# Start-up path: splitting and reordering the constants load, and re-placing the tile transposes among the first strip's matmuls

A Trainium2 kernel in raw Bass, reviewed for correctness before it was run.

## The reference

~~~python
import jax, jax.numpy as jnp
from jax import lax
import numpy as np
D_MODEL = 1024
BATCH = 1
SEQ = 512
DEPTH = 1
DEC_BATCH = 1
DEC_SEQ = 256
PAST_LEN = 128
A_GROUPS = 8
A_WIDTH = 512
A_CHUNK = 128
A_GROUP_DIM = A_WIDTH // A_GROUPS
HG_HEADS = 8
HG_DK = 128
HG_DV = 128
HG_WIDTH = HG_HEADS * HG_DK
HG_CHUNK = 32
N_IN = 2 * A_WIDTH + 5 * HG_WIDTH + 2 * D_MODEL
N_EXPERTS = 64
TOP_K = 6
N_GROUPS = 8
TOPK_GROUPS = 4
EXPERT_DIM = 256
SHARED_DIM = 256
ROUTED_SCALE = 2.5
MOE_BLOCK = 128
ALPHA = (2.0 * DEPTH) ** 0.25
BETA = (8.0 * DEPTH) ** -0.25
LN_EPS = 1e-5
RMS_EPS = 1e-6
kernel_name = "hybrid_gmlp_hgrn2_moe_encoder"
def layer_norm(x, g, b):
    xf = x.astype(jnp.float32)
    mu = xf.mean(-1, keepdims=True)
    var = jnp.square(xf - mu).mean(-1, keepdims=True)
    return ((xf - mu) * lax.rsqrt(var + LN_EPS) * g + b).astype(x.dtype)
def split_in(h):
    sizes = (A_WIDTH, A_WIDTH, HG_WIDTH, HG_WIDTH, HG_WIDTH, HG_WIDTH, HG_WIDTH, D_MODEL, D_MODEL)
    cuts = [int(c) for c in np.cumsum(sizes)[:-1]]
    return jnp.split(h, cuts, axis=-1)
def gmlp_branch(u, v, ln_g, ln_b, ws, sb):
    u = jax.nn.gelu(u)
    v = layer_norm(jax.nn.gelu(v), ln_g, ln_b)
    B, S, _ = v.shape
    vc = v.reshape(B, S // A_CHUNK, A_CHUNK, A_GROUPS, A_GROUP_DIM)
    mixed = jnp.einsum('gts,bnsgc->bntgc', ws, vc) + sb[:, :, None]
    return u * mixed.reshape(B, S, A_WIDTH)
def hgrn2_scan(q, k, logf, v):
    B, S, H, DK = q.shape
    DV = v.shape[-1]
    n = S // HG_CHUNK
    def chunks(t):
        return t.reshape(B, n, HG_CHUNK, H, t.shape[-1]).transpose(1, 0, 3, 2, 4)
    tri = jnp.tril(jnp.ones((HG_CHUNK, HG_CHUNK), dtype=bool))
    def step(state, inp):
        qc, kc, gc, vc = inp
        b = jnp.cumsum(gc, axis=2)
        diff = b[:, :, :, None, :] - b[:, :, None, :, :]
        dec = jnp.where(tri[:, :, None], jnp.exp(jnp.minimum(diff, 0.0)), 0.0)
        scores = jnp.einsum('bhtk,bhsk,bhtsk->bhts', qc, kc, dec)
        o = (jnp.einsum('bhts,bhsv->bhtv', scores, vc)
             + jnp.einsum('bhtk,bhkv->bhtv', qc * jnp.exp(b), state))
        b_last = b[:, :, -1:, :]
        state = (jnp.exp(b_last[:, :, 0, :, None]) * state
                 + jnp.einsum('bhsk,bhsv->bhkv', kc * jnp.exp(b_last - b), vc))
        return state, o
    init = jnp.zeros((B, H, DK, DV), jnp.float32)
    _, o = lax.scan(step, init, (chunks(q), chunks(k), chunks(logf), chunks(v)))
    return o.transpose(1, 0, 3, 2, 4).reshape(B, S, H, DV)
def hgrn2_branch(q, f_fwd, f_bwd, i_in, g_out, lb, norm_g):
    B, S, _ = q.shape
    f32 = jnp.float32
    def heads(t):
        return t.astype(f32).reshape(B, S, HG_HEADS, HG_DK)
    qh = heads(jax.nn.silu(q))
    vh = heads(i_in)
    def gates(fpre, lb_dir):
        f = lb_dir + (1.0 - lb_dir) * jax.nn.sigmoid(fpre.astype(f32))
        return heads(1.0 - f), heads(jnp.log(f))
    kf, gf = gates(f_fwd, lb[0])
    kb, gb = gates(f_bwd, lb[1])
    o_f = hgrn2_scan(qh, kf, gf, vh)
    o_b = jnp.flip(hgrn2_scan(jnp.flip(qh, 1), jnp.flip(kb, 1), jnp.flip(gb, 1), jnp.flip(vh, 1)), 1)
    o = o_f + o_b
    o = o * lax.rsqrt(jnp.mean(jnp.square(o), -1, keepdims=True) + RMS_EPS)
    o = o.reshape(B, S, HG_WIDTH) * norm_g * jax.nn.silu(g_out.astype(f32))
    return o.astype(q.dtype)
def moe_ffn(x, w_router, router_bias, w_e_gate, w_e_up, w_e_down, w_sh_gate, w_sh_up, w_sh_down):
    B, S, D = x.shape
    f32 = jnp.float32
    xt = x.reshape(-1, D)
    T = xt.shape[0]
    scores = jax.nn.sigmoid((xt @ w_router).astype(f32))
    biased = scores + router_bias.astype(f32)
    grp_score = lax.top_k(biased.reshape(T, N_GROUPS, N_EXPERTS // N_GROUPS), 2)[0].sum(-1)
    _, grp_idx = lax.top_k(grp_score, TOPK_GROUPS)
    grp_mask = jnp.any(grp_idx[..., None] == jnp.arange(N_GROUPS), axis=1)
    allowed = jnp.where(jnp.repeat(grp_mask, N_EXPERTS // N_GROUPS, axis=1), biased, -jnp.inf)
    _, idx = lax.top_k(allowed, TOP_K)
    w = jnp.take_along_axis(scores, idx, axis=1)
    w = w / w.sum(-1, keepdims=True) * ROUTED_SCALE
    TK = T * TOP_K
    flat_e = idx.reshape(-1).astype(jnp.int32)
    order = jnp.argsort(flat_e)
    sorted_e = flat_e[order]
    tok = (order // TOP_K).astype(jnp.int32)
    gate = w.reshape(-1)[order]
    counts = jnp.bincount(flat_e, length=N_EXPERTS).astype(jnp.int32)
    padded = (counts + MOE_BLOCK - 1) // MOE_BLOCK * MOE_BLOCK
    pad_end = jnp.cumsum(padded)
    pad_start = pad_end - padded
    start = jnp.cumsum(counts) - counts
    dest = pad_start[sorted_e] + jnp.arange(TK, dtype=jnp.int32) - start[sorted_e]
    n_blocks = -(-TK // MOE_BLOCK) + N_EXPERTS
    P = n_blocks * MOE_BLOCK
    buf_tok = jnp.full((P,), T, jnp.int32).at[dest].set(tok)
    buf_gate = jnp.zeros((P,), f32).at[dest].set(gate)
    blk_exp = jnp.minimum(jnp.searchsorted(pad_end, jnp.arange(n_blocks, dtype=jnp.int32) * MOE_BLOCK, side='right'), N_EXPERTS - 1)
    x_pad = jnp.concatenate([xt, jnp.zeros((1, D), xt.dtype)], axis=0)
    def run_block(args):
        t_idx, g, e = args
        xb = x_pad[t_idx]
        hb = jax.nn.silu(xb @ w_e_gate[e]) * (xb @ w_e_up[e])
        return (hb @ w_e_down[e]).astype(f32) * g[:, None]
    yb = lax.map(run_block, (buf_tok.reshape(n_blocks, MOE_BLOCK), buf_gate.reshape(n_blocks, MOE_BLOCK), blk_exp))
    routed = jnp.zeros((T + 1, D), f32).at[buf_tok].add(yb.reshape(P, D))[:T]
    shared = (jax.nn.silu(xt @ w_sh_gate) * (xt @ w_sh_up)) @ w_sh_down
    return (routed + shared.astype(f32)).astype(x.dtype).reshape(B, S, D)
def encoder_layer(x, lb, w_in, a_ln_g, a_ln_b, a_ws, a_sb, hg_norm_g, w_pa, w_pb, w_o,
                  ln1_g, ln1_b, w_router, router_bias, w_e_gate, w_e_up, w_e_down,
                  w_sh_gate, w_sh_up, w_sh_down, ln2_g, ln2_b):
    h = x @ w_in
    u_a, v_a, q, f_fwd, f_bwd, i_in, g_out, gate_a, gate_b = split_in(h)
    a = gmlp_branch(u_a, v_a, a_ln_g, a_ln_b, a_ws, a_sb) @ w_pa
    r = hgrn2_branch(q, f_fwd, f_bwd, i_in, g_out, lb, hg_norm_g) @ w_pb
    mixed = jax.nn.sigmoid(gate_a) * a + jax.nn.sigmoid(gate_b) * r
    x = layer_norm(ALPHA * x + mixed @ w_o, ln1_g, ln1_b)
    y = moe_ffn(x, w_router, router_bias, w_e_gate, w_e_up, w_e_down, w_sh_gate, w_sh_up, w_sh_down)
    return layer_norm(ALPHA * x + y, ln2_g, ln2_b)
def encode(x, p):
    (ln_in_g, ln_in_b, w_in, a_ln_g, a_ln_b, a_ws, a_sb, hg_lb_logits, hg_norm_g, w_pa, w_pb, w_o,
     ln1_g, ln1_b, w_router, router_bias, w_e_gate, w_e_up, w_e_down, w_sh_gate, w_sh_up, w_sh_down,
     ln2_g, ln2_b) = p
    x = layer_norm(x, ln_in_g, ln_in_b)
    lb_all = jnp.cumsum(jax.nn.softmax(hg_lb_logits.astype(jnp.float32), axis=1), axis=1)
    for l in range(DEPTH):
        x = encoder_layer(x, lb_all[:, l], w_in[l], a_ln_g[l], a_ln_b[l], a_ws[l], a_sb[l], hg_norm_g[l],
                          w_pa[l], w_pb[l], w_o[l], ln1_g[l], ln1_b[l], w_router[l], router_bias[l],
                          w_e_gate[l], w_e_up[l], w_e_down[l], w_sh_gate[l], w_sh_up[l], w_sh_down[l],
                          ln2_g[l], ln2_b[l])
    return x
def setup_inputs(seed: int = 0) -> dict:
    key = jax.random.key(seed)
    ks = iter(jax.random.split(key, 40))
    nrm = lambda shape, s: jax.random.normal(next(ks), shape, jnp.float32) * s
    gain = lambda shape: 1.0 + nrm(shape, 0.02)
    L, D, E = DEPTH, D_MODEL, N_EXPERTS
    return {
        "x_prompt": nrm((BATCH, SEQ, D), 1.0),
        "x_sample": nrm((DEC_BATCH, DEC_SEQ, D), 1.0),
        "ln_in_g": gain((D,)),
        "ln_in_b": nrm((D,), 0.02),
        "w_in": nrm((L, D, N_IN), D ** -0.5),
        "a_ln_g": gain((L, A_WIDTH)),
        "a_ln_b": nrm((L, A_WIDTH), 0.02),
        "a_ws": nrm((L, A_GROUPS, A_CHUNK, A_CHUNK), A_CHUNK ** -0.5),
        "a_sb": gain((L, A_CHUNK, A_GROUPS)),
        "hg_lb_logits": nrm((2, L + 1, HG_WIDTH), 0.5),
        "hg_norm_g": gain((L, HG_WIDTH)),
        "w_pa": nrm((L, A_WIDTH, D), A_WIDTH ** -0.5 * BETA),
        "w_pb": nrm((L, HG_WIDTH, D), HG_WIDTH ** -0.5 * BETA),
        "w_o": nrm((L, D, D), D ** -0.5 * BETA),
        "ln1_g": gain((L, D)),
        "ln1_b": nrm((L, D), 0.02),
        "w_router": nrm((L, D, E), D ** -0.5),
        "router_bias": nrm((L, E), 0.01),
        "w_e_gate": nrm((L, E, D, EXPERT_DIM), D ** -0.5),
        "w_e_up": nrm((L, E, D, EXPERT_DIM), D ** -0.5),
        "w_e_down": nrm((L, E, EXPERT_DIM, D), EXPERT_DIM ** -0.5 * BETA),
        "w_sh_gate": nrm((L, D, SHARED_DIM), D ** -0.5),
        "w_sh_up": nrm((L, D, SHARED_DIM), D ** -0.5),
        "w_sh_down": nrm((L, SHARED_DIM, D), SHARED_DIM ** -0.5 * BETA),
        "ln2_g": gain((L, D)),
        "ln2_b": nrm((L, D), 0.02),
    }
def reference(x_prompt, x_sample, ln_in_g, ln_in_b, w_in, a_ln_g, a_ln_b, a_ws, a_sb, hg_lb_logits,
              hg_norm_g, w_pa, w_pb, w_o, ln1_g, ln1_b, w_router, router_bias, w_e_gate, w_e_up,
              w_e_down, w_sh_gate, w_sh_up, w_sh_down, ln2_g, ln2_b):
    params = (ln_in_g, ln_in_b, w_in, a_ln_g, a_ln_b, a_ws, a_sb, hg_lb_logits, hg_norm_g, w_pa, w_pb, w_o,
              ln1_g, ln1_b, w_router, router_bias, w_e_gate, w_e_up, w_e_down, w_sh_gate, w_sh_up,
              w_sh_down, ln2_g, ln2_b)
    y_prompt = encode(x_prompt, params)
    y_sample = encode(x_sample, params)
    return (y_prompt, y_sample)
_drawn_inputs = setup_inputs
def setup_inputs(seed=0):
    import zlib
    import numpy as np
    out = dict(_drawn_inputs(seed))
    spreads = {}
    factors = {'a_ln_g': 3.808,
     'a_ln_b': 4.451,
     'a_sb': 3.509,
     'hg_lb_logits': 2.811,
     'hg_norm_g': 4.383,
     'ln2_g': 2.851,
     'ln2_b': 2.806}
    for name, (base, spread) in spreads.items():
        noise = np.random.default_rng([zlib.crc32(name.encode()), seed]).standard_normal(out[name].shape)
        drawn = base * np.exp(spread * noise) if base else spread * noise
        out[name] = __import__('jax').numpy.asarray(drawn.astype(out[name].dtype))
    for name, factor in factors.items():
        out[name] = (out[name] * factor).astype(out[name].dtype)
    return out
~~~

## The kernel before

This version passed the check below.

Parts that the change does not touch are left out, as marked.

~~~python
from contextlib import ExitStack
import numpy as np
import concourse.bass as bass
import concourse.mybir as mybir
F32 = mybir.dt.float32
I32 = mybir.dt.int32
U32 = mybir.dt.uint32
ALU = mybir.AluOpType
ACT = mybir.ActivationFunctionType
AX = mybir.AxisListType
P = 128
D = 1024
SEQ, DEC_SEQ = 512, 256
T = SEQ + DEC_SEQ
NT = T // P
NTP = SEQ // P
KC = D // P
HALF = T // 2
AW = 512
AG = 8
AGD = AW // AG
H = 8
DK = 128
LEVELS = 7
HB = P // 2
QB = P // 4
NEAR = 5
E = 64
EG = 8
TOPK = 6
TOPG = 4
F = 256
KSTRIDE = 8
UNIT = 32
UNITS = P // UNIT
# ... lines 36 to 42 left out
ROOMS = rooms()
TURN = ranks_in_turn()
STARTS = [sum(ROOMS[r] for r in TURN[:j]) for j in range(E + 1)]
NR = -(-STARTS[E] // UNITS)
ODD = NR % 2
# ... lines 48 to 55 left out
NREST = most_rest_blocks()
NCOL = NR + NREST + 1
STORES = 16 * ((NR - ODD) // 2)
GATHERS = STORES + 16
NB = 6
EW = 6 * D
SCALE = 2.5
ALPHA = 2.0 ** 0.25
LN_EPS = 1e-5
RMS_EPS = 1e-6
BIG = 1e30
NOWHERE = 1 << 20
C_U, C_V, C_Q, C_FF, C_FB, C_I, C_G, C_GA, C_GB = 0, 512, 1024, 2048, 3072, 4096, 5120, 6144, 7168
K_IDENT = 0
K_ONES = K_IDENT + P
K_TRI = K_ONES + P
K_IOTA = K_TRI + P
K_MASK = K_IOTA + P
K_IOTAP = K_MASK + (NEAR + 1) * QB
K_RANK = K_IOTAP + 1
K_START = K_RANK + 1
K_ROOM = K_START + 1
K_DST = K_ROOM + 1
NCONST = K_DST + NT * TOPK
FILLS = 11
USES = 6
PRE = 5 * NT
PARTS = 6 * KC
POST = PRE + 6 * H + NT
BESIDE = (0, 7, 11, 16, 22, 27, 33, 38, 44, 46, 48)
FWD_TILES = (0, 1, 2, 4)
BWD_TILES = (3, 2, 1, 5)
def constants():
    c = np.zeros((P, NCONST), np.float32)
    p = np.arange(P)
    c[:, K_IDENT:K_IDENT + P] = np.eye(P)
    c[:, K_ONES:K_ONES + P] = 1.0
    c[:, K_TRI:K_TRI + P] = p[:, None] < p[None, :]
    c[:, K_IOTA:K_IOTA + P] = p[None, :]
# ... lines 95 to 132 left out
def build(nc, d):
    with ExitStack() as ctx:
        def sb(name, words, dt=F32):
            return ctx.enter_context(nc.sbuf_tensor(name, [P, words], dt))
        def ps(name, words):
            return ctx.enter_context(nc.psum_tensor(name, [P, words], F32))
        def sem(name):
            return ctx.enter_context(nc.semaphore(name))
        con = sb("con", NCONST)
        rA = sb("rA", KC * T)
        rB = sb("rB", KC * T)
# ... lines 144 to 163 left out
        nbi = sb("nbi", 8, I32)
        ident = con[:, K_IDENT:K_IDENT + P]
        ones = con[:, K_ONES:K_ONES + P]
        tri = con[:, K_TRI:K_TRI + P]
        iota = con[:, K_IOTA:K_IOTA + P]
        def slabs(ap, c):
            return ap.rearrange("p (c n) -> p c n", c=c)
# ... lines 171 to 199 left out
        OFF = {"q": 3 * T, "P": 4 * T, "k": 6 * T, "S": 8 * T, "Q0": 10 * T, "Q1": 11 * T,
# ... lines 201 to 211 left out
        NK = NT * TOPK
# ... lines 213 to 234 left out
        OH = P + 2 * NCOL
        OH_FLIGHT = 2 * D // OH
# ... lines 237 to 256 left out
        hT = [slabs(rows[:, (4 + n) * F:(5 + n) * F], 2) for n in range(2)]
        sh_hT = [slabs(r, 2) for r in (rows[:, 4 * F:5 * F], rows[:, 5 * F:6 * F], *(
            aTr[:, 2 * D + n * F:2 * D + (n + 1) * F] for n in range(4)))]
        tblg = rows[:, 6 * F:6 * F + P]
        tbld = rows[:, 6 * F + P:6 * F + 2 * P]
        tbldi = rows[:, 6 * F + 2 * P:6 * F + 3 * P].bitcast(I32)
        tblti = rows[:, 6 * F + 3 * P:6 * F + 4 * P].bitcast(I32)
        tokcol, dstcol, gcol = nbi[:, 4:5], nbi[:, 5:6], nbi[:, 6:7].bitcast(F32)
        pg = ps("pg", 1024)
        pA = ps("pA", 1024)
        pB = ps("pB", 1024)
        pX = ps("pX", 1024)
        pair = [pA, pB]
        pairY = [pB, pX]
        sh_out = [pX[:, 0:512], pB[:, 0:512]]
        gu = [pA[:, n * 512:(n + 1) * 512] for n in range(2)]
        hTp = [slabs(pX[:, n * 512:n * 512 + F], 2) for n in range(2)]
        def logits_at(i):
            return pX[0:E, 0:P] if i < NT - 2 else pA[0:E, (i - NT + 2) * P:(i - NT + 3) * P]
        def turned_logits_at(i):
            return pX[:, 512:512 + E] if i < NT - 2 else pA[:, 512 + (i - NT + 2) * E:512 + (i - NT + 3) * E]
        def big_bank(fill):
            return (pg, pX)[(fill // 2) % 2 if fill < 4 else 0][:, (fill % 2) * 512:(fill % 2) * 512 + 512]
        s_con = sem("constants_loaded")
        s_x = [sem(f"x_loaded{i}") for i in range(NT)]
        s_rows = sem("ln_rows_loaded")
        s_aln = sem("gmlp_ln_rows_loaded")
        s_ln1 = sem("ln1_rows_loaded")
        s_ln2 = sem("ln2_rows_loaded")
        s_misc = sem("small_params_loaded")
        dve = sem("dve_chain")
        pool = sem("pool_chain")
        var_ready = sem("variance_ready")
        std_ready = sem("std_ready")
        x1_ready = sem("x1_ready")
        x1_stored = sem("x1_stored")
        t_filled = sem("transposes_in_psum")
        t_evicted = sem("transposes_in_sbuf")
        s_strip = [sem(f"strip_loaded{n}") for n in range(2)]
        s_hw = [sem(f"column_weights_loaded{m}") for m in range(3)]
        g_filled = sem("product_in_psum")
        g_evicted = sem("product_in_sbuf")
        v_normed = sem("gmlp_v_normed")
        ws_filled = sem("ws_transposed")
        ws_evicted = sem("ws_in_sbuf")
        mix_filled = sem("mix_in_psum")
        a_ready = sem("gmlp_a_ready")
        lb_filled = sem("lb_logits_transposed")
        lb_sub = sem("lb_logits_centred")
        lb_exp = sem("lb_exp_ready")
        cur_taken = sem("gates_taken")
        diag_ready = sem("diag_ready")
        lvl_ready = sem("level_ready")
        ke_ready = sem("k_decayed_ready")
        st_ready = sem("states_ready")
        hg_filled = sem("recurrence_in_psum")
        hg_used = sem("recurrence_psum_used")
        ke_evicted = sem("k_transposed_in_sbuf")
        far_taken = sem("far_scores_in_sbuf")
        mid_taken = sem("middle_scores_in_sbuf")
        near_taken = sem("near_scores_in_sbuf")
        o_evicted = sem("o_in_sbuf")
        s_cleared = sem("suffix_products_cleared")
        s_gstrip = sem("g_strip_loaded")
        r_done = sem("r_ready")
        rt_evicted = sem("rT_in_sbuf")
        rt_filled = sem("rT_in_psum")
        s_pa = sem("w_pa_loaded")
        s_pb = sem("w_pb_loaded")
        pa_filled = sem("a_projected")
        pb_filled = sem("r_projected")
        pa_taken = sem("a_projection_taken")
        pb_taken = sem("r_projection_taken")
        m_ready = sem("mixed_ready")
        s_wo = sem("w_o_loaded")
        of_filled = sem("out_projection_in_psum")
        z_taken = sem("out_projection_taken")
        x2_ready = sem("x2_ready")
        x2_stored = sem("x2_stored")
        x2t_filled = sem("x2T_in_psum")
        x2t_evicted = sem("x2T_in_sbuf")
        s_wr = sem("router_loaded")
        s_wsh = sem("shared_expert_loaded")
        lg_filled = sem("logits_in_psum")
        lg_evicted = sem("logits_in_sbuf")
        lgt_filled = sem("logits_token_major")
        sc_ready = sem("scores_ready")
        before_ready = sem("selections_before_ready")
        sel_ready = sem("selection_ready")
        pos_filled = sem("positions_in_psum")
        oh_ready = sem("slot_onehots_ready")
        ohp_ready = sem("place_onehots_ready")
        low_ready = sem("slots_ready")
        oh_used = sem("slot_onehots_used")
        key_ready = sem("experts_compared")
        rank_filled = sem("expert_ranks_in_psum")
        match_ready = sem("expert_turns_ready")
        room_filled = sem("expert_rooms_in_psum")
        blk_ready = sem("turn_column_ready")
        blk_filled = sem("turn_row_in_psum")
        blki_ready = sem("turns_ready")
        rest_ready = sem("rest_column_ready")
        rest_filled = sem("rest_row_in_psum")
        resti_ready = sem("rest_experts_ready")
        tb_ready = sem("tables_ready")
        sh_gu = sem("shared_gate_up_in_psum")
        sh_silu = sem("shared_silu_ready")
        sh_h = sem("shared_hidden_ready")
        sh_ht = sem("shared_hiddenT_in_psum")
        sh_hte = sem("shared_hiddenT_ready")
        sh_y = sem("shared_down_in_psum")
        sh_acc = sem("shared_added")
        acc_ready = sem("residual_scaled")
        s_wgu = [sem(f"w_gate_up_loaded{n}") for n in range(NB)]
        s_wd = [sem(f"w_down_loaded{n}") for n in range(NB)]
        gu_filled = sem("gate_up_in_psum")
        silu_ready = sem("silu_ready")
        h_ready = sem("hidden_ready")
        ht_filled = sem("hiddenT_in_psum")
        ht_ready = sem("hiddenT_ready")
        y_filled = sem("down_in_psum")
        rest_free = sem("rest_weights_used")
        y_ready = sem("y_ready")
        gc_ready = sem("gate_column_ready")
        xg_loaded = [sem(f"rows_gathered{n}") for n in range(2)]
        xt_filled = sem("gathered_T_in_psum")
        xt_ready = sem("gathered_T_ready")
        y_stored = [sem(f"y_scattered{n}") for n in range(2)]
        s_yb = [[sem(f"routed_rows_loaded{n}_{m}") for m in range(2)] for n in range(NB - 1)]
        mean_ready = sem("row_means_ready")
        yb_used = sem("last_routed_rows_added")
        sum_filled = sem("routed_rows_summed")
        sum_taken = sem("routed_sums_taken")
        out_ready = sem("out_ready")
        out_stored = sem("out_stored")
        block = ctx.enter_context(nc.Block())
        @block.sync
        def _(sp):
            w_in = d["w_in"].rearrange("(p c) n -> p c n", c=KC)
            sp.dma_start(x_in[:, 0, :], d["x_prompt"][0:P, :]).then_inc(s_x[0], 16)
            sp.dma_start(con[:, :], d["consts"]).then_inc(s_con, 16)
            sp.dma_start(rows[:, 0:D], d["ln_in_g"].to_broadcast([P, D])).then_inc(s_rows, 16)
            sp.dma_start(rows[:, D:], d["ln_in_b"].to_broadcast([P, D])).then_inc(s_rows, 16)
            def load_x(i):
                src = d["x_prompt"][i * P:(i + 1) * P, :] if i < NTP else \
                    d["x_sample"][(i - NTP) * P:(i - NTP + 1) * P, :]
                sp.dma_start(x_in[:, i, :], src).then_inc(s_x[i], 16)
            load_x(1)
            for n, c0 in enumerate((C_U, C_V, C_I, C_I + 512, C_G)):
                if n >= 2:
                    sp.wait_ge(g_filled, NT * (n - 1))
                sp.dma_start(strip[n % 2], w_in[:, :, c0:c0 + 512]).then_inc(s_strip[n % 2], 16)
                if n == 0:
                    for i in range(2, NT):
                        load_x(i)
                    sp.dma_start(ws_sb, d["a_ws"].rearrange("g t s -> t g s")).then_inc(s_misc, 16)
                    sp.dma_start(sbt[:, :], d["a_sb"]).then_inc(s_misc, 16)
                    sp.dma_start(nrow, d["hg_norm_g"].to_broadcast([P, D])).then_inc(s_misc, 16)
                    sp.dma_start(lbraw[0:4 * H, :], d["hg_lb_logits"].rearrange(
                        "a l (h k) -> (a l h) k", h=H)).then_inc(s_misc, 16)
            sp.wait_ge(x1_ready, NT)
            for i in range(NT):
                sp.dma_start(d["x1_dram"][i * P:(i + 1) * P, :], x_in[:, i, :]).then_inc(x1_stored, 16)
            sp.dma_start(rows[:, 0:AW], d["a_ln_g"].to_broadcast([P, AW])).then_inc(s_aln, 16)
            sp.dma_start(rows[:, AW:2 * AW], d["a_ln_b"].to_broadcast([P, AW])).then_inc(s_aln, 16)
            for m, c0 in enumerate((C_Q, C_FF, C_FB)):
                sp.dma_start(hw3[m], w_in[:, :, c0:c0 + DK]).then_inc(s_hw[m], 16)
            sp.wait_ge(v_normed, 1)
            for m in range(2):
                sp.dma_start(g_strip[m], w_in[:, 4 * m:4 * m + 4, C_G + 512:C_G + D]).then_inc(s_gstrip, 16)
            with sp.Fori(1, H) as h:
                for m, c0 in enumerate((C_Q, C_FF, C_FB)):
                    sp.wait_ge(g_filled, PRE + 2 * (m + 1) + (h - 1) * 6)
                    sp.dma_start(hw3[m], w_in[:, :, bass.ds(c0 + h * DK, DK)]).then_inc(s_hw[m], 16)
            for m, c0 in enumerate((C_GA, C_GB)):
                sp.wait_ge(g_filled, PRE + 6 * H - 4 + 2 * m)
                sp.dma_start(hw3[m], w_in[:, :, c0:c0 + P]).then_inc(s_hw[m], 16)
            with sp.Fori(1, KC) as f:
                for m, c0 in enumerate((C_GA, C_GB)):
                    sp.wait_ge(g_filled, POST + 2 * (m + 1) + (f - 1) * 4)
                    sp.dma_start(hw3[m], w_in[:, :, bass.ds(c0 + f * P, P)]).then_inc(s_hw[m], 16)
            w_pa = d["w_pa"].rearrange("(p c) n -> p c n", c=4)
            w_pb = d["w_pb"].rearrange("(p c) n -> p c n", c=KC)
            sp.wait_ge(g_filled, POST + 4 * KC)
            sp.dma_start(hw3[0][:, 0:4, :], w_pa[:, :, 0:P]).then_inc(s_pa, 16)
            sp.dma_start(hw3[1], w_pb[:, :, 0:P]).then_inc(s_pb, 16)
            with sp.Fori(1, KC) as f:
                sp.wait_ge(pa_filled, f)
                sp.dma_start(hw3[0][:, 0:4, :], w_pa[:, :, bass.ds(f * P, P)]).then_inc(s_pa, 16)
                sp.wait_ge(pb_filled, f)
                sp.dma_start(hw3[1], w_pb[:, :, bass.ds(f * P, P)]).then_inc(s_pb, 16)
            sp.wait_ge(rt_filled, NT)
            sp.dma_start(wo_sb, d["w_o"].rearrange("(c p) n -> p c n", p=P)).then_inc(s_wo, 16)
            sp.dma_start(wsh[:, :, 0:F], d["w_sh_gate"].rearrange("(p c) n -> p c n", c=KC)).then_inc(s_wsh, 16)
            sp.dma_start(wsh[:, :, F:], d["w_sh_up"].rearrange("(p c) n -> p c n", c=KC)).then_inc(s_wsh, 16)
            sp.dma_start(rows[:, 0:D], d["ln1_g"].to_broadcast([P, D])).then_inc(s_ln1, 16)
            sp.dma_start(rows[:, D:], d["ln1_b"].to_broadcast([P, D])).then_inc(s_ln1, 16)
            sp.dma_start(wr_sb, d["w_router"].rearrange("(p c) n -> p c n", c=KC)).then_inc(s_wr, 16)
            sp.dma_start(bias[:, :], d["router_bias"].to_broadcast([P, E])).then_inc(s_wr, 16)
            sp.wait_ge(pa_filled, KC)
            sp.dma_start(wsh_d, d["w_sh_down"].rearrange("(j p) n -> p j n", p=P)).then_inc(s_wsh, 16)
            sp.wait_ge(m_ready, KC)
            sp.wait_ge(x1_stored, 16 * NT)
            for i in range(NT):
                sp.dma_start(x1_back[:, i, :], d["x1_dram"][i * P:(i + 1) * P, :]).then_inc(s_x[i], 16)
            for i in range(NT):
                sp.wait_ge(x2_ready, i + 1)
                sp.dma_start(d["x2_dram"][i * P:(i + 1) * P, :], x2[:, i, :]).then_inc(x2_stored, 16)
            def load_gate_up(e, n):
                sp.dma_start(gate_up[n], d["w_e_gate_up"][bass.ds(e, 1), :, :].rearrange("e p n -> (e p) n")).then_inc(s_wgu[n], 16)
            def load_down(e, n):
                sp.dma_start(down_rows[n], d["w_e_down"][bass.ds(e, 1), :, :].rearrange("e p n -> (e p) n")).then_inc(s_wd[n], 16)
            def expert_in_turn(j):
                return sp.value_load(blki[0:1, j:j + 1], min_val=0, max_val=E - 1)
            sp.wait_ge(blki_ready, 1)
            sp.wait_ge(of_filled, NT)
            for j in range(NB):
                if j == 2:
                    sp.wait_ge(x2_stored, 16 * NT)
                    sp.wait_ge(x2t_filled, NT)
                    sp.wait_ge(acc_ready, NT)
                if j == 3:
                    sp.wait_ge(oh_ready, 1)
                if j == 4:
                    sp.wait_ge(sh_gu, NT)
                e = expert_in_turn(j)
                load_gate_up(e, j)
                load_down(e, j)
            for t in range(NR):
                for j in range(E - NB):
                    if last_round(j) == t:
                        sp.wait_ge(gu_filled, t + 1)
                        load_gate_up(expert_in_turn(j + NB), j % NB)
                for j in range(E - NB):
                    if last_round(j) == t - 1:
                        sp.wait_ge(y_filled, t)
                        load_down(expert_in_turn(j + NB), j % NB)
            more = E % NB
            sp.wait_ge(resti_ready, 1)
            nrest = sp.value_load(nbi[0:1, 0:1], min_val=1, max_val=NREST)
            with sp.Fori(0, nrest) as r:
                e = sp.value_load(resti[0:1, bass.ds(r, 1)], min_val=0, max_val=E - 1)
                sp.wait_ge(rest_free, r + 1)
                load_gate_up(e, more)
                load_down(e, more)
            rest_stores = sp.value_load(nbi[0:1, 1:2], min_val=STORES + 16, max_val=STORES + 16 * NREST)
            rest_gathers = sp.value_load(nbi[0:1, 2:3], min_val=GATHERS + 16, max_val=GATHERS + 16 * NREST)
            sp.wait_ge(y_filled, NR)
            sp.dma_start(ln2[:, 0:D], d["ln2_g"].to_broadcast([P, D])).then_inc(s_ln2, 16)
            sp.dma_start(ln2[:, D:2 * D], d["ln2_b"].to_broadcast([P, D])).then_inc(s_ln2, 16)
            sp.wait_ge(y_stored[1 - ODD], 16 * ((NR + 1 - (1 - ODD)) // 2))
            sp.wait_ge(y_stored[ODD], rest_stores)
            sp.wait_ge(xg_loaded[1 - ODD], 16 * ((NR + 1) // 2))
            sp.wait_ge(xg_loaded[ODD], rest_gathers)
            yb = d["y_dram"].rearrange("(t k) n -> t k n", k=KSTRIDE)
            for i in range(NT):
                if i == NB - 1:
                    sp.wait_ge(sum_filled, 1)
                    sp.wait_ge(yb_used, 2)
                n = i % (NB - 1)
                for m in range(2):
                    three = slice(3 * m, 3 * m + 3)
                    sp.dma_start(land[n][:, three, :], yb[i * P:(i + 1) * P, three, :]).then_inc(s_yb[n][m], 16)
            for i in range(NT):
                sp.wait_ge(out_ready, i + 1)
                dst = d["y_prompt"][i * P:(i + 1) * P, :] if i < NTP else \
                    d["y_sample"][(i - NTP) * P:(i - NTP + 1) * P, :]
                sp.dma_start(dst, normal[i]).then_inc(out_stored, 16)
            sp.wait_ge(out_stored, 16 * NT)
        @block.tensor
        def _(pe):
            mm, tr = nc.tensor.matmul, nc.tensor.transpose
            pe.wait_ge(s_con, 16)
            def x1_transposed(i):
                pe.wait_ge(x1_ready, i + 1)
                if i >= 2:
                    pe.wait_ge(t_evicted, i - 1)
                for c in range(KC):
                    last = tr(pair[i % 2][:, c * P:(c + 1) * P], x_in[:, i, c:D:KC], ident)
                last.then_inc(t_filled, 1)
            x1_transposed(0)
            for n in range(5):
                pe.wait_ge(s_strip[n % 2], 16 * (n // 2 + 1))
                for i in range(NT):
                    fill = n * NT + i
                    if n == 0:
                        if i < NT - 1:
                            x1_transposed(i + 1)
                        pe.wait_ge(t_evicted, i + 1)
                    if fill >= NT:
                        pe.wait_ge(g_evicted, fill - 1)
                    elif fill >= 4:
                        pe.wait_ge(g_evicted, fill - 3)
                    for c in range(KC):
                        last = mm(big_bank(fill), x1T[:, c, i * P:(i + 1) * P],
                                  strip[n % 2][:, c, :], start=(c == 0), stop=(c == KC - 1))
                    last.then_inc(g_filled, 1)
                if n == 1:
                    pe.wait_ge(s_misc, 64)
                    tr(pX[:, 0:4 * H], lbraw[0:4 * H, :], ident[0:4 * H, 0:4 * H]).then_inc(lb_filled, 1)
                    for g in range(AG):
                        last = tr(pA[:, g * P:(g + 1) * P], ws_sb[:, g, :], ident)
                    last.then_inc(ws_filled, 1)
            pe.wait_ge(ws_evicted, 1)
            pe.wait_ge(v_normed, 1)
            for g in range(AG):
                if g >= 2:
                    pe.wait_ge(a_ready, g - 1)
                mm(pB[:, (g % 2) * 512:(g % 2) * 512 + NT * AGD], wsT[:, g, :],
                   vn_tok[:, :, g * AGD:(g + 1) * AGD], start=True, stop=True).then_inc(mix_filled, 1)
            def head_products(nxt, first, end):
                for y in range(first, end):
                    x, c = y // KC, y % KC
                    m, n = x // 2, x % 2
                    if c == 0:
                        if n == 0:
                            pe.wait_ge(s_hw[m], nxt * 16 + 16)
                        pe.wait_ge(g_evicted, nxt * 6 + (PRE + x - 1))
                    last = mm(pg[:, n * 512:n * 512 + HALF], hw3[m][:, c, :], x1T[:, c, n * HALF:(n + 1) * HALF],
                              start=(c == 0), stop=(c == KC - 1))
                    if c == KC - 1:
                        last.then_inc(g_filled, 1)
            def g_products(first, end):
                for y in range(first, end):
                    i, c = y // KC, y % KC
                    if c == 0:
                        if i == 0:
                            pe.wait_ge(s_gstrip, 32)
                        pe.wait_ge(g_evicted, PRE + 6 * H + i - 1)
                    last = mm(pg[:, (i % 2) * 512:(i % 2) * 512 + 512], x1T[:, c, i * P:(i + 1) * P],
                              g_strip[c // 4][:, c % 4, :], start=(c == 0), stop=(c == KC - 1))
                    if c == KC - 1:
                        last.then_inc(g_filled, 1)
            head_products(0, 0, PARTS)
            pe.wait_ge(a_ready, AG)
            for i in range(NT):
                if i >= 2:
                    pe.wait_ge(t_evicted, NT + i - 1)
                for c in range(4):
                    last = tr(pair[i % 2][:, c * P:(c + 1) * P], u_tok[:, i, c:AW:4], ident)
                last.then_inc(t_filled, 1)
            pe.wait_ge(t_evicted, 2 * NT)
            def recurrence(h, products, first=False):
                def start(step):
                    if step == 0:
                        if not first:
                            pe.wait_ge(o_evicted, h)
                    elif 2 <= step < 8:
                        pe.wait_ge(hg_used, h * USES + (step - 1))
                    elif step == 8:
                        pe.wait_ge(mid_taken, 2 * h + 2)
                    elif step == 9:
                        pe.wait_ge(far_taken, 2 * h + 2)
                    return pair[step % 2]
                def diag():
                    buf = start(0)
                    pe.wait_ge(diag_ready, h + 1)
                    for g in range(4):
                        last = mm(slabs(buf[g * QB:(g + 1) * QB, 0:NT * QB], NT), ones[:, 0:QB],
                                  at(rEF, OFF["prod"] + g * QB, [[P, NT], [1, QB]]), start=True, stop=True)
                    last.then_inc(hg_filled, 1)
                def level(j):
                    buf = start(j + 1)
                    pe.wait_ge(lvl_ready, h * LEVELS + (j + 1))
                    kt = hv(f"K{j % 2}")
                    qt = hv(f"Q{j % 2}")
                    for i in range(NT):
                        w = QB if j < NEAR else HB
                        for g in range(P // w):
                            a = i * P + g * w
                            b = a if j < LEVELS - 1 else i * P + (1 - g) * w
                            last = mm(buf[g * w:(g + 1) * w, i * w:(i + 1) * w], kt[:, a:a + w], qt[:, b:b + w],
                                      start=True, stop=True)
                    last.then_inc(hg_filled, 1)
                def k_transposed():
                    buf = start(8)
                    pe.wait_ge(ke_ready, 2 * h + 1)
                    for s in range(8):
                        i = FWD_TILES[s] if s < 4 else BWD_TILES[s - 4]
                        o = (s // 4) * T + i * P
                        last = tr(buf[:, s * P:(s + 1) * P], hv("S", 2)[:, o:o + P], ident)
                    last.then_inc(hg_filled, 1)
                def increments():
                    buf = start(9)
                    pe.wait_ge(ke_evicted, h + 1)
                    for s in range(8):
                        i = FWD_TILES[s] if s < 4 else BWD_TILES[s - 4]
                        last = mm(buf[:, s * P:(s + 1) * P], keT[:, s, :], v_tok[:, i, bass.ds(h * DK, DK)],
                                  start=True, stop=True)
                    last.then_inc(hg_filled, 1)
                def outputs():
                    buf = start(10)
                    pe.wait_ge(ke_ready, 2 * h + 2)
                    pe.wait_ge(st_ready, h + 1)
                    pe.wait_ge(far_taken, 2 * h + 2)
                    pe.wait_ge(near_taken, 4 * h + 4)
                    qe = hv("k", 2)
                    for i in range(NT):
                        o = (i // 3) * 512 + (i % 3) * P
                        terms = [(hv("AT")[:, i * P:(i + 1) * P], v_tok[:, i, bass.ds(h * DK, DK)])]
                        if i not in (0, NTP):
                            s = FWD_TILES.index(i - 1)
                            terms.append((qe[:, i * P:(i + 1) * P], states[:, s, :]))
                        if i not in (NTP - 1, NT - 1):
                            s = 4 + BWD_TILES.index(i + 1)
                            terms.append((qe[:, T + i * P:T + (i + 1) * P], states[:, s, :]))
                        for n, (a, b) in enumerate(terms):
                            last = mm(buf[:, o:o + P], a, b, start=(n == 0), stop=(n == len(terms) - 1))
                    last.then_inc(hg_filled, 1)
                def beside(n):
                    products(BESIDE[n], BESIDE[n + 1])
                beside(0)
                diag()
                for j in range(LEVELS):
                    level(j)
                    beside(1 + j)
                k_transposed()
                beside(1 + LEVELS)
                increments()
                beside(2 + LEVELS)
                outputs()
            recurrence(0, lambda first, end: head_products(1, first, end), True)
            with pe.Fori(1, H - 1) as h:
                recurrence(h, lambda first, end: head_products(h + 1, first, end))
            recurrence(H - 1, g_products)
            def gate_products(f):
                for m in range(2):
                    pe.wait_ge(s_hw[m], 16 * H + 16 + f * 16)
                    for n in range(2):
                        x = 2 * m + n
                        pe.wait_ge(g_evicted, f * 4 + (POST + x - 1))
                        for c in range(KC):
                            last = mm(pg[:, n * 512:n * 512 + HALF], hw3[m][:, c, :],
                                      x1T[:, c, n * HALF:(n + 1) * HALF], start=(c == 0), stop=(c == KC - 1))
                        last.then_inc(g_filled, 1)
            with pe.Fori(0, KC) as f:
                gate_products(f)
            pe.wait_ge(o_evicted, H)
            for i in range(NT):
# ... lines 696 to 749 left out
            for i in range(NT):
                if i >= 2:
                    pe.wait_ge(z_taken, i - 1)
                for n in range(2):
                    for c in range(KC):
                        if i == 0 and n == 0:
                            pe.wait_ge(m_ready, c + 1)
                        if i >= 2 and n == 0 and c == KC // 2:
                            router_turn(i - 2)
                        last = mm(pair[i % 2][:, n * 512:(n + 1) * 512], mT[:, c, i * P:(i + 1) * P],
# ... lines 760 to 880 left out
            def hidden_turn(t):
# ... lines 882 to 885 left out
                for k in range(2):
                    last = tr(hTp[n][:, k, :], hid[n][:, k * P:(k + 1) * P], ident)
                    if k == 0 and t == last_round(more + NB * (used - 1)) + 1:
                        last.then_inc(rest_free, 1)
                last.then_inc(ht_filled, 1)
# ... lines 891 to 1141 left out
        def _(ve):
# ... lines 1143 to 1219 left out
            def masked_in(h, j):
                mask = con[:, K_MASK + j * QB:K_MASK + (j + 1) * QB].bitcast(I32)
                v.copy_predicated(slabs(near[:, :], NT), bass.AP(mask.tensor, mask.offset, [list(mask.ap[0]), [0, NT], [1, QB]]),
                                  slabs(pair[(j + 1) % 2][:, 0:NT * QB], NT)).then_inc(hg_used, 1)
# ... lines 1224 to 1241 left out
            def head(h):
                for j in range(LEVELS):
# ... lines 1244 to 1256 left out
                    if j == 0:
                        ve.wait_ge(hg_filled, h * FILLS + 1)
                        same = con[:, K_MASK + NEAR * QB:K_MASK + (NEAR + 1) * QB]
                        v.tensor_tensor(slabs(near[:, :], NT), slabs(pair[0][:, 0:NT * QB], NT),
                                        bass.AP(same.tensor, same.offset, [list(same.ap[0]), [0, NT], [1, QB]]),
# ... lines 1262 to 1394 left out
            def turns():
# ... lines 1396 to 1398 left out
                link(v.tensor_scalar(keycol[low_e], pA[0:E, (NT + 1) * E:(NT + 1) * E + 1], float(E),
                                     con[0:E, K_IOTAP:K_IOTAP + 1], ALU.mult, ALU.subtract))
                link(v.scalar_tensor_tensor(out=keyrow[low_e], in0=cnt[low_e], scalar=float(E), in1=iota[low_e, 0:E],
                                            op0=ALU.mult, op1=ALU.subtract))
                v.tensor_scalar(ahead[low_e], keyrow[low_e], keycol[low_e], None, ALU.is_lt).then_inc(key_ready, 1)
                ve.wait_ge(rank_filled, 1)
                v.tensor_scalar(match[low_e], pA[0:E, 768:768 + E], con[0:E, K_RANK:K_RANK + 1], None,
                                ALU.is_equal).then_inc(match_ready, 1)
                ve.wait_ge(match_ready, 1)
# ... lines 1408 to 1435 left out
            def rest_blocks():
                link(v.tensor_scalar(spent, incl, con[:, K_IOTAP:K_IOTAP + 1], None, ALU.is_le))
                link(v.tensor_reduce(bexp[:, 1:2], spent, AX.X, ALU.add))
                v.tensor_scalar(bexp[:, 1:2], bexp[:, 1:2], float(E - 1), None, ALU.min).then_inc(rest_ready, 1)
# ... lines 1440 to 1450 left out
            for rep, col in ((starts_rep, K_START), (rooms_rep, K_ROOM)):
                link(v.tensor_scalar(rep[0:E], ones[0:E, :], con[0:E, col:col + 1], None, ALU.mult))
            link(v.tensor_copy(pairs_in[:, 0:NK], con[:, K_DST:K_DST + NK]))
            for i in range(NT):
                x2_tile(i)
# ... lines 1456 to 1581 left out
_INS = ("x_prompt", "x_sample", "ln_in_g", "ln_in_b", "w_in", "a_ln_g", "a_ln_b", "a_ws", "a_sb",
        "hg_lb_logits", "hg_norm_g", "w_pa", "w_pb", "w_o", "ln1_g", "ln1_b", "w_router", "router_bias",
        "w_e_gate", "w_e_up", "w_e_down", "w_sh_gate", "w_sh_up", "w_sh_down", "ln2_g", "ln2_b")
_ROWS = {"ln_in_g", "ln_in_b", "a_ln_g", "a_ln_b", "hg_norm_g", "ln1_g", "ln1_b", "router_bias", "ln2_g", "ln2_b"}
def kernel(**inputs):
# ... lines 1587 to 1599 left out
    arrays["w_e_down"] = np.ascontiguousarray(down.reshape(E, 2, P, D).transpose(0, 2, 1, 3)).reshape(E, P, 2 * D)
    arrays["consts"] = constants()
    for name, a in arrays.items():
        d[name] = nc.dram_tensor(name, a.shape, mybir.dt.from_np(a.dtype), kind="ExternalInput").ap()
    d["y_prompt"] = nc.dram_tensor("y_prompt", (SEQ, D), F32, kind="ExternalOutput").ap()
    d["y_sample"] = nc.dram_tensor("y_sample", (DEC_SEQ, D), F32, kind="ExternalOutput").ap()
    d["x1_dram"] = nc.dram_tensor("x1_dram", (T, D), F32).ap()
    d["x2_dram"] = nc.dram_tensor("x2_dram", (T, D), F32).ap()
    d["y_dram"] = nc.dram_tensor("y_dram", (T * KSTRIDE, D), F32).ap()
# ... lines 1609 to 1612 left out
~~~

## The change

The change shortens the time to the first matmul. Only the identity block of the constants is loaded early, behind the layer-norm rows, because the first transposes need nothing else; the remaining columns follow after the input tiles, and the tensor engine waits for them before the work that follows the second strip. The transposes of the next input tile move into the middle of the current tile's accumulation. The tensor engine can then start on a tile that is ready instead of first stalling on the next tile's layer norm.

~~~diff
--- before.py
+++ after.py
@@ -393,11 +393,11 @@
         @block.sync
         def _(sp):
             w_in = d["w_in"].rearrange("(p c) n -> p c n", c=KC)
             sp.dma_start(x_in[:, 0, :], d["x_prompt"][0:P, :]).then_inc(s_x[0], 16)
-            sp.dma_start(con[:, :], d["consts"]).then_inc(s_con, 16)
             sp.dma_start(rows[:, 0:D], d["ln_in_g"].to_broadcast([P, D])).then_inc(s_rows, 16)
             sp.dma_start(rows[:, D:], d["ln_in_b"].to_broadcast([P, D])).then_inc(s_rows, 16)
+            sp.dma_start(con[:, 0:K_ONES], d["consts"][:, 0:K_ONES]).then_inc(s_con, 16)
             def load_x(i):
                 src = d["x_prompt"][i * P:(i + 1) * P, :] if i < NTP else \
                     d["x_sample"][(i - NTP) * P:(i - NTP + 1) * P, :]
                 sp.dma_start(x_in[:, i, :], src).then_inc(s_x[i], 16)
@@ -408,8 +408,9 @@
                 sp.dma_start(strip[n % 2], w_in[:, :, c0:c0 + 512]).then_inc(s_strip[n % 2], 16)
                 if n == 0:
                     for i in range(2, NT):
                         load_x(i)
+                    sp.dma_start(con[:, K_ONES:], d["consts"][:, K_ONES:]).then_inc(s_con, 16)
                     sp.dma_start(ws_sb, d["a_ws"].rearrange("g t s -> t g s")).then_inc(s_misc, 16)
                     sp.dma_start(sbt[:, :], d["a_sb"]).then_inc(s_misc, 16)
                     sp.dma_start(nrow, d["hg_norm_g"].to_broadcast([P, D])).then_inc(s_misc, 16)
                     sp.dma_start(lbraw[0:4 * H, :], d["hg_lb_logits"].rearrange(
@@ -539,20 +540,21 @@
                 pe.wait_ge(s_strip[n % 2], 16 * (n // 2 + 1))
                 for i in range(NT):
                     fill = n * NT + i
                     if n == 0:
-                        if i < NT - 1:
-                            x1_transposed(i + 1)
                         pe.wait_ge(t_evicted, i + 1)
                     if fill >= NT:
                         pe.wait_ge(g_evicted, fill - 1)
                     elif fill >= 4:
                         pe.wait_ge(g_evicted, fill - 3)
                     for c in range(KC):
+                        if n == 0 and c == KC // 2 and i < NT - 1:
+                            x1_transposed(i + 1)
                         last = mm(big_bank(fill), x1T[:, c, i * P:(i + 1) * P],
                                   strip[n % 2][:, c, :], start=(c == 0), stop=(c == KC - 1))
                     last.then_inc(g_filled, 1)
                 if n == 1:
+                    pe.wait_ge(s_con, 32)
                     pe.wait_ge(s_misc, 64)
                     tr(pX[:, 0:4 * H], lbraw[0:4 * H, :], ident[0:4 * H, 0:4 * H]).then_inc(lb_filled, 1)
                     for g in range(AG):
                         last = tr(pA[:, g * P:(g + 1) * P], ws_sb[:, g, :], ident)
~~~

## The check

The check is the build for the chip, then a run in the instruction-level simulator with its race detector on. The run must end, and the outputs must be finite and agree with the reference within bounds. The ways it can end:

A. it passes
B. a data race: two accesses to the same memory (SBUF, PSUM or DRAM) that nothing orders, a PSUM bank conflict among them
C. a semaphore race: a wait that different increments can meet, or an increment or clear that is not ordered with a wait and can change what the wait sees
D. deadlock or hang: instructions wait on each other for ever, whether the build finds the cycle, the simulator stops, or the run times out
E. NaN or inf turns up in an output or on the way
F. wrong values: finite, but they differ from the reference by more than the check allows
G. a read of memory that was never written or still holds another tile's data, or an access out of bounds
H. the build refuses the kernel: no space, an operand or instruction that the hardware rules do not allow, or a check of the builder such as low-precision accumulation
I. the chip stops the program with an error

## The review, before the run

**Constants semaphore (highest risk).** `s_con` used to have one producer, a single DMA of all of `con`, and `pe.wait_ge(s_con, 16)` meant that it had landed. Now two DMAs on the sync queue each add 16. One loads `con[:, 0:K_ONES]`; the other loads `con[:, K_ONES:]`.

Between the two, sync issues `load_x(1)`, the first strip and `load_x(2..5)`. The only wait in that loop is under `if n >= 2`, and the second constants DMA sits in the `n == 0` branch. Nothing makes it wait for the first DMA to land or for the tensor engine to pass its wait, so both can be in flight together.

The Trainium skill's DMA page says that a DMA's 16 is built from separate engine completions, that completion is not FIFO per issuing engine, and that two in-flight DMAs on one semaphore can satisfy a partial wait early. For example, 10 increments from the identity load plus 6 from the later load reach 16 while part of the identity is missing. On HWDGE a transfer with k < 16 posts 16 − k at once. Both loads here span 128 partitions, so k is probably 16, but the mixture is still possible.

The first wait can therefore be met by different increments, and the transposes behind it read `ident`. The second wait, `pe.wait_ge(s_con, 32)`, is sound because it needs both.

The rest of the visible file avoids this pattern:
- `s_x` has one semaphore per tile, and `s_yb` has one per half.
- `s_misc` is waited at its total of 64, and `s_gstrip` at its total of 32.
- `s_strip` and `s_hw` are reused, but a `g_filled` wait precedes each reload.

**Consumers of the later columns.** `ones` in `diag()` is read by the tensor engine after its wait for 32. The masks on the vector engine are read behind `hg_filled`, which follows that wait. The later routing constants come much later still. An omitted `s_con` wait at 16 on another engine could share the same fault.

**Transposes inside an accumulation.** The group for `fill` 0 to 3 accumulates in the four halves of `pg` and `pX`; fills 4 and 5 return to `pg`. The transposes write `pair[...]`, which is `pA` or `pB`. The banks are disjoint, so no start flag clears the open group's bits. `router_turn(i - 2)` already sits at `c == KC // 2` in the passing version.

**Reuse of `pA` and `pB`.** `x1_transposed(i)` still waits `t_evicted, i - 1` for `i >= 2`, so tile 2 waits for tile 0's eviction. The counts are unchanged: six `t_filled` increments and one `g_filled` per fill.

**Deadlock.** Transpose `i + 1` now follows `t_evicted, i + 1` and, from fill 4, `g_evicted, fill - 3`. At `i = 4` the engine waits for `g_evicted >= 1` before issuing transpose 5. This would hang only if the evictor drains all six transposed tiles before the first product. That code is omitted, so this is the second doubt. It would show after the first `s_con` wait in any case.

**Reuse of product banks.** Fill 4 reuses fill 0's bank after `g_evicted >= 1`, and fill 5 reuses fill 1's after 2. Fill 6 reuses fill 4's bank after 5. None of this changed.

**Shapes and numerics.** The slices `0:K_ONES` and `K_ONES:` cover all NCONST columns without overlap, with matching shapes and fp32. The order of sums within each group is unchanged, so values should not move if ordering holds.

**Least trusted place.** `pe.wait_ge(s_con, 16)`, now that a second unordered DMA increments `s_con`.

A 13%, B 5%, C 71%, D 7%, E 1%, F 1%, G 1%, H 1%, I 0%.

Forecast: C

## The result

The version failed with a semaphore race.

~~~text
SemaphoreRace: PE (I-2166) waits for semaphore $100 constants_loaded >= 16, which can be met by SP (I-55) (incremented it to 16) and also by SP (I-62) (incremented it to 32): on hardware the wait may pass after either.
~~~

## The repair

A later version passed the same check. Against the failing version:

~~~diff
--- before.py
+++ after.py
@@ -271,18 +271,19 @@
         sh_out = [pX[:, 0:512], pB[:, 0:512]]
         gu = [pA[:, n * 512:(n + 1) * 512] for n in range(2)]
         hTp = [slabs(pX[:, n * 512:n * 512 + F], 2) for n in range(2)]
         def logits_at(i):
             return pX[0:E, 0:P] if i < NT - 2 else pA[0:E, (i - NT + 2) * P:(i - NT + 3) * P]
         def turned_logits_at(i):
             return pX[:, 512:512 + E] if i < NT - 2 else pA[:, 512 + (i - NT + 2) * E:512 + (i - NT + 3) * E]
         def big_bank(fill):
             return (pg, pX)[(fill // 2) % 2 if fill < 4 else 0][:, (fill % 2) * 512:(fill % 2) * 512 + 512]
+        s_ident = sem("identity_loaded")
         s_con = sem("constants_loaded")
         s_x = [sem(f"x_loaded{i}") for i in range(NT)]
         s_rows = sem("ln_rows_loaded")
         s_aln = sem("gmlp_ln_rows_loaded")
         s_ln1 = sem("ln1_rows_loaded")
         s_ln2 = sem("ln2_rows_loaded")
         s_misc = sem("small_params_loaded")
         dve = sem("dve_chain")
         pool = sem("pool_chain")
@@ -390,19 +391,19 @@
         out_ready = sem("out_ready")
         out_stored = sem("out_stored")
         block = ctx.enter_context(nc.Block())
         @block.sync
         def _(sp):
             w_in = d["w_in"].rearrange("(p c) n -> p c n", c=KC)
             sp.dma_start(x_in[:, 0, :], d["x_prompt"][0:P, :]).then_inc(s_x[0], 16)
             sp.dma_start(rows[:, 0:D], d["ln_in_g"].to_broadcast([P, D])).then_inc(s_rows, 16)
             sp.dma_start(rows[:, D:], d["ln_in_b"].to_broadcast([P, D])).then_inc(s_rows, 16)
-            sp.dma_start(con[:, 0:K_ONES], d["consts"][:, 0:K_ONES]).then_inc(s_con, 16)
+            sp.dma_start(con[:, 0:K_ONES], d["consts"][:, 0:K_ONES]).then_inc(s_ident, 16)
             def load_x(i):
                 src = d["x_prompt"][i * P:(i + 1) * P, :] if i < NTP else \
                     d["x_sample"][(i - NTP) * P:(i - NTP + 1) * P, :]
                 sp.dma_start(x_in[:, i, :], src).then_inc(s_x[i], 16)
             load_x(1)
             for n, c0 in enumerate((C_U, C_V, C_I, C_I + 512, C_G)):
                 if n >= 2:
                     sp.wait_ge(g_filled, NT * (n - 1))
                 sp.dma_start(strip[n % 2], w_in[:, :, c0:c0 + 512]).then_inc(s_strip[n % 2], 16)
@@ -521,45 +522,47 @@
             for i in range(NT):
                 sp.wait_ge(out_ready, i + 1)
                 dst = d["y_prompt"][i * P:(i + 1) * P, :] if i < NTP else \
                     d["y_sample"][(i - NTP) * P:(i - NTP + 1) * P, :]
                 sp.dma_start(dst, normal[i]).then_inc(out_stored, 16)
             sp.wait_ge(out_stored, 16 * NT)
         @block.tensor
         def _(pe):
             mm, tr = nc.tensor.matmul, nc.tensor.transpose
-            pe.wait_ge(s_con, 16)
+            pe.wait_ge(s_ident, 16)
             def x1_transposed(i):
                 pe.wait_ge(x1_ready, i + 1)
                 if i >= 2:
                     pe.wait_ge(t_evicted, i - 1)
                 for c in range(KC):
                     last = tr(pair[i % 2][:, c * P:(c + 1) * P], x_in[:, i, c:D:KC], ident)
                 last.then_inc(t_filled, 1)
             x1_transposed(0)
             for n in range(5):
                 pe.wait_ge(s_strip[n % 2], 16 * (n // 2 + 1))
                 for i in range(NT):
                     fill = n * NT + i
                     if n == 0:
+                        if i == NT - 2:
+                            x1_transposed(i + 1)
                         pe.wait_ge(t_evicted, i + 1)
                     if fill >= NT:
                         pe.wait_ge(g_evicted, fill - 1)
                     elif fill >= 4:
                         pe.wait_ge(g_evicted, fill - 3)
                     for c in range(KC):
-                        if n == 0 and c == KC // 2 and i < NT - 1:
+                        if n == 0 and c == KC // 2 and i < NT - 2:
                             x1_transposed(i + 1)
                         last = mm(big_bank(fill), x1T[:, c, i * P:(i + 1) * P],
                                   strip[n % 2][:, c, :], start=(c == 0), stop=(c == KC - 1))
                     last.then_inc(g_filled, 1)
                 if n == 1:
-                    pe.wait_ge(s_con, 32)
+                    pe.wait_ge(s_con, 16)
                     pe.wait_ge(s_misc, 64)
                     tr(pX[:, 0:4 * H], lbraw[0:4 * H, :], ident[0:4 * H, 0:4 * H]).then_inc(lb_filled, 1)
                     for g in range(AG):
                         last = tr(pA[:, g * P:(g + 1) * P], ws_sb[:, g, :], ident)
                     last.then_inc(ws_filled, 1)
             pe.wait_ge(ws_evicted, 1)
             pe.wait_ge(v_normed, 1)
             for g in range(AG):
                 if g >= 2:
~~~

## Which parts matter

Each of these was run through the same check:

- the repair without its part at lines 530 to 530 (from `pe.wait_ge(s_con, 16)`) of the failing version: passed the check
- the repair without its part at lines 399 to 399 (from `sp.dma_start(con[:, 0:K_ONES], d["consts"][:, 0:K_ONES]).then_inc(s_co`) of the failing version: deadlocked ("DeadlockException: Deadlock detected! / simulate(): machine quiescent with 36 timeline(s) still parked — deadlock: /   core 0 I-10273: parked on DeviceAcquire { device: Engine { engine: Activation, component: WAIT_STAGE }, role: OTHER, parts: DeviceParts { mask: 65535, mode: 0 } }")
- the repair without its part at lines 544 to 544 (from `pe.wait_ge(t_evicted, i + 1)`) of the failing version: deadlocked ("DeadlockException: Deadlock detected! / simulate(): machine quiescent with 69 timeline(s) still parked — deadlock: /   core 0 I-10263: parked on DeviceAcquire { device: Engine { engine: Activation, component: WAIT_STAGE }, role: OTHER, parts: DeviceParts { mask: 65535, mode: 0 } }")
- the repair without its part at lines 550 to 550 (from `if n == 0 and c == KC // 2 and i < NT - 1:`) of the failing version: failed with a data race ("PsumBankConflict: PSUM bank conflict (core 0): Activation READ(pA) and the earlier PE WRITE(pA) both use PSUM bank 2, partitions 0-31, and nothing orders them: the earlier instruction is PE instruction #365 and engine Activation is only synchronized with PE instructions through #361. Two engines may not access one 2048-byte PSUM bank within the same 32-partition quadrant at the same time, reads included and whether or not their bytes overlap (here partitions 0-127 on PE and 0-127 on Activation): the bank is one single-ported RAM per partition and the har")
- the repair without its part at lines 556 to 556 (from `pe.wait_ge(s_con, 32)`) of the failing version: deadlocked ("DeadlockException: Deadlock detected! / simulate(): machine quiescent with 37 timeline(s) still parked — deadlock: /   core 0 I-10275: parked on DeviceAcquire { device: Engine { engine: Activation, component: WAIT_STAGE }, role: OTHER, parts: DeviceParts { mask: 65535, mode: 0 } }")
- only the part of the repair at lines 280 to 280 (from `s_con = sem("constants_loaded")`) of the failing version: failed with a semaphore race, as before

## Why

**The fault.** The sync queue now fills `con` with two DMAs that share one semaphore:

- `sp.dma_start(con[:, 0:K_ONES], d["consts"][:, 0:K_ONES]).then_inc(s_con, 16)`
- `sp.dma_start(con[:, K_ONES:], d["consts"][:, K_ONES:]).then_inc(s_con, 16)`

The tensor engine still begins with `pe.wait_ge(s_con, 16)`, which meant "everything landed" when there was one load.

Counting sync's DMAs in code order, the identity load is the 4th. After it come `load_x(1)`, the first strip and `load_x(2)` to `load_x(5)`. The rest of the constants is the 11th. The distance of seven matches `SP (I-55)` and `SP (I-62)`.

Sync issues no wait between them, since `if n >= 2` does not apply in the `n == 0` branch. Both increments can therefore be outstanding when the tensor engine waits for 16, and the tool says that either can meet it. The later wait for 32 needs both and is not named.

**What removes it.** The declaration of `s_ident`, the identity load's `.then_inc(s_ident, 16)` and the later `pe.wait_ge(s_con, 16)` give each load its own count. Every wait shown on these two semaphores then has one possible producer, which is a cure and not a silencing. The runs show how these lines depend on each other:

- Only the declaration: the race remains.
- Without the change at 399: sync's identity load raises `s_con`. The tensor engine's opening `pe.wait_ge(s_ident, 16)` then has no producer, and the run deadlocks.
- Without the change at 556: sync's only increment of `s_con` shown is the 16 in the `n == 0` branch. After strip `n == 1` the tensor engine waits for 32, which never comes.
- Without the change at 530: passed. The opening wait is then on `s_con`, met only by the rest of the constants.

In that last variant no shown line waits for `s_ident`, and the early start is lost. Why the detector accepts the reads of `ident` is not shown. By the skill's DMA page a later DMA's completion does not in general prove an earlier one's, so 530 should stay.

**The transpose lines.** Lines 544 and 550 do not bear on the message. They move the issue of tile 5's transposes (NT = 6) from the middle of fill 4 back to before that trip's waits, as in the version before. They must go together:

- Without 544, the transposes cover tiles 0 to 4 only. The wait `pe.wait_ge(t_evicted, i + 1)` at `i = 5` needs 6 where only five tiles were issued, so the tensor engine could not pass it even if it got there; the run deadlocks.
- Without 550, tile 5 is transposed twice and `t_filled` gets one increment too many. Counting tensor-engine matmuls and transposes from 1: 240 strip matmuls, 56 transposes, 9 for `lbraw` and `ws_sb`, 8 mixes and 48 head products make 361. The four transposes of the first `u_tok` tile into `pA` are 362 to 365. The message names exactly #361 and #365: the surplus increment lets Activation read `pA` before that tile's transposes are ordered ahead of it. The reader's own wait is in omitted lines.

**Not settled.** The semaphore lines alone, without both 544 and 550, were not run. In the failing version, at `i = 4`, the tensor engine first passes `pe.wait_ge(g_evicted, fill - 3)`, that is 1, and issues tile 5's transposes afterwards. If an evictor in omitted code takes all six tiles before the first product, that would hang. The repair restores the old place, but no run shows whether that was needed.

## On a chip

Yes, it can do harm: the skill's DMA page reports two in-flight DMAs on one semaphore letting a wait pass while a few partitions were still stale, and here the transposes would then read an incomplete `ident`. One DMA engine would have to post both its increments before another posts its first, across about 4.5 MiB of loads issued between the two, and the tensor engine also waits for `x1_ready` first, so wrong results are possible but probably rare; no chip run is shown.

## The review in hindsight

The review named the fault and chose its letter. The deciding step was to list sync's instructions between the two constants loads and find that "The only wait in that loop is under `if n >= 2`", so both increments could be in flight while the tensor engine waited for the lower total. It also separated the sound wait for 32 from the unsound wait for 16, which agrees with the tool naming only the latter.

Its second doubt, that at `i = 4` the engine waits for `g_evicted >= 1` before issuing transpose 5, is the very order that the repair's other two lines undo. No run keeps the semaphore lines of the repair and takes both of those lines away together, so that doubt was neither confirmed nor closed. No real flaw is visible in the steps that led to the forecast.

## What to carry to other kernels

When one load is split in two, recheck every wait on its semaphore: a wait below the total, with both DMAs able to be in flight, can be met by either. Give each part its own semaphore, and change the producer and the waits together; two of the runs that changed one without the other deadlocked, and the one that left the opening wait on `s_con` passed although no shown line then waits for the identity load. When a call that increments a semaphore moves inside a loop, count its calls over all trips: one missing call deadlocked, and one extra let a later reader through early and ended in a PSUM bank conflict.
